# A change to a kernel

A Trainium2 kernel in raw Bass. Each change is traced through the code before it is run; then its result is given, and at the end why.

## The inputs

From the reference program:

~~~python
D_MODEL = 1024
BATCH = 1
SEQ = 512
DEPTH = 1
MLSTM_HEADS = 4
MLSTM_HEAD_DIM = D_MODEL // 8
MLSTM_WIDTH = MLSTM_HEADS * MLSTM_HEAD_DIM
HGRN_HEADS = 4
HGRN_HEAD_DIM = D_MODEL // 8
HGRN_WIDTH = HGRN_HEADS * HGRN_HEAD_DIM
MIX_WIDTH = MLSTM_WIDTH + HGRN_WIDTH
CONV_WIDTH = 4
MLSTM_CHUNK = 64
HGRN_CHUNK = 16
D_FF = ((8 * D_MODEL // 3 + 255) // 256) * 256
FFN_RESIDUAL_WEIGHT = 0.5
EPS = 1e-6
N_MOD = 9
M_NEG = -1e30
PROJ_SPLITS = [MLSTM_WIDTH, MLSTM_WIDTH, MLSTM_WIDTH, MLSTM_WIDTH, 2 * MLSTM_HEADS,
               HGRN_WIDTH, HGRN_WIDTH, HGRN_WIDTH, HGRN_WIDTH]
PROJ_WIDTH = sum(PROJ_SPLITS)
PROJ_IDX = list(np.cumsum(PROJ_SPLITS)[:-1])
DEPTH_2 = 2
N_MIXERS = 2
D_FF_2 = 4 * D_MODEL
NORM_EPS = 1e-6
GLA_HEADS = 4
GLA_DK = D_MODEL // 2 // GLA_HEADS
GLA_DV = D_MODEL // GLA_HEADS
GLA_GATE_RANK = 16
GLA_TAU = 16.0
GLA_CHUNK = 64
GLA_IN = 2 * GLA_HEADS * GLA_DK + 2 * D_MODEL + GLA_GATE_RANK
DIFF_HEADS = 8
DIFF_DV = 2 * DIFF_DH
Q_BLOCK = 128
def setup_inputs(seed=0):
    out = dict(first_inputs(seed))
    for name, value in second_inputs(seed + 1).items():
        if name != "x":
            out[name + "_2"] = value
    return out
def setup_inputs(seed=0):
    import zlib
    import numpy as np
    out = dict(_drawn_inputs(seed))
    spreads = {}
    factors = {'ffn1_pre_g': 4.922,
     'ffn1_post_g': 6.568,
     'mix_pre_g': 2.886,
     'mix_post_g': 3.35,
     'mlstm_conv_b': 64.0,
     'mlstm_norm_g': 20.392,
     'hgrn_lb_logits': 2.69,
     'hgrn_norm_g': 4.793,
     'ffn2_pre_g': 5.425,
     'ffn2_post_g': 7.495,
     'gla_b_a_2': 4.99,
     'gla_b_r_2': 8.0,
     'gla_norm_g_2': 5.782,
     'diff_lambda_2': 2.817,
     'diff_subln_g_2': 6.263}
    for name, (base, spread) in spreads.items():
        noise = np.random.default_rng([zlib.crc32(name.encode()), seed]).standard_normal(out[name].shape)
        drawn = base * np.exp(spread * noise) if base else spread * noise
        out[name] = __import__('jax').numpy.asarray(drawn.astype(out[name].dtype))
    for name, factor in factors.items():
        out[name] = (out[name] * factor).astype(out[name].dtype)
    return out
~~~

## The kernel

This version passes the check below. Parts that the changes do not touch are left out, as marked.

~~~python
import math
from collections import deque
from contextlib import ExitStack
import numpy as np
import concourse.bass as bass
from concourse import mybir
S = 512
D = 1024
# ... lines 9 to 19 stand in the diff
MAGIC = 12582912.0
# ... lines 21 to 27 stand in the diff
    ("diff_subln_g_2", 1), ("final_g_2", 8), ("mlstm_gate_b", 1), ("diff_lambda_2", 256),
]
IDENT, ONES, PERM, CAUS, CNEG, INVF_C, EPS_C, HPI_C, SEL_C, SEL_R, SEL_M, NCONST = \
# ... lines 31 to 37 left out
STARTS = [0, 512, 896, 1152]
def param_offsets():
    at, out = 0, {}
# ... lines 41 to 44 left out
def constants():
# ... lines 46 to 62 left out
    c[:, SEL_R + 15] = 1.0
    m = np.zeros((128, 7, 128), np.float32)
# ... lines 65 to 71 stand in the diff
        self.rehearsal = True
    def begin(self):
        self.rehearsal, self.count = False, {}
    def up(self, kind, *key, bank=None):
        if kind not in self.sem:
            self.sem[kind] = self.make("s_" + kind)
        n = self.count[kind] = self.count.get(kind, 0) + 1
        if self.rehearsal:
            assert (kind, key) not in self.at, (kind, key)
            self.at[kind, key] = n
            if bank is not None:
                self.emptied[bank] = (kind, key)
        assert self.at[kind, key] == n, (kind, key)
        return self.sem[kind], 1
    def on(self, kind, *key):
        if self.rehearsal:
            return None, 1
        return self.sem[kind], self.at[kind, key]
class Banks:
# ... lines 91 to 94 left out
        self.turn, self.before = deque(range(len(self.tiles))), {}
# ... lines 96 to 99 left out
        before, self.before[b], self.of[key] = self.before.get(b), key, b
        return self.tiles[b], before
    def let_go(self, key):
        self.turn.append(self.of[key])
    def at(self, *key):
        return self.tiles[self.of.get(key, 0)]
# ... lines 106 to 111 left out
    def wait_ge(self, sem, value):
        if sem is None:
            return
        if self.seen.get(sem.name, 0) < value:
            self.seen[sem.name] = value
            self.engine.wait_ge(sem, value)
class Rehearsal:
    def matmul(self, *operands, **settings):
        return self
# ... lines 121 to 132 left out
def plan(k, dram):
    lin, ada, marks = [], {}, {}
    def add_units(name, tag, i0, i1, width=1024):
# ... lines 136 to 138 left out
    def add(name, tag, width=1024):
# ... lines 140 to 150 left out
    for layer in range(2):
# ... lines 152 to 160 left out
        for g in range(4):
            add(f"{b}_up{g}", f"{b}_up{g}")
# ... lines 163 to 185 stand in the diff
    def count(self, tag):
        assert self.k.lin[self.u][2] == tag, (self.k.lin[self.u], tag)
        self.u += 1
        return self.u - 1
class Pe(Engine):
    def bank(self, *key, hold=False):
        tile, before = self.k.banks.take(key, hold)
        if before is not None and not self.sig.rehearsal:
            self.w.wait_ge(*self.sig.on(self.sig.emptied[before][0], *self.sig.emptied[before][1]))
        return tile
    def linear(self, tag, x, order=range(8), kts=None):
        w, sig, e, k = self.w, self.sig, self.e, self.k
        xh, xl, lo, st = x
        u = self.count(tag)
        out = self.bank("u", u)
        w.wait_ge(*sig.on("wlo", u))
        order = list(order if kts is None else range(kts))
# ... lines 203 to 209 stand in the diff
        c = slice(128 * kt, 128 * kt + 128)
        wh, wl = k.whi[:, u % NW, c], k.wlo[:, u % NW, c]
        e.matmul(out, wh, xh[:, kt, :], start=first, stop=False)
        e.matmul(out, wh, xl[:, kt, :], start=False, stop=False)
        mm = e.matmul(out, wl, xh[:, kt, :], start=False, stop=last)
        if last:
            mm.then_inc(*self.sig.up("lin", u))
    def pair(self, tags, x, hi, order=range(8), hook_at=None, hook=None):
        w, sig, e, k = self.w, self.sig, self.e, self.k
        xh, xl, lo, st = x
        us = [self.count(tag) for tag in tags]
        outs = [self.bank("u", u) for u in us]
        order = list(order)
        for kt in order:
            if kt == hook_at:
                hook()
            w.wait_ge(*sig.on(hi, *st, kt))
            for u, out in zip(us, outs):
                w.wait_ge(*sig.on("wlo", u))
# ... lines 229 to 231 left out
        for u, out in zip(us, outs):
            for kt in order:
                w.wait_ge(*sig.on(lo, *st, kt))
# ... lines 235 to 241 stand in the diff
        outs = [self.bank("t", self.u, j) for j in range(4)]
        for kp in range(4):
            u = self.count(tag)
            w.wait_ge(*sig.on("wlo", u))
            for j in range(4):
                for k2 in range(2):
                    kt = 2 * kp + k2
                    w.wait_ge(*sig.on(lo, *st, kt))
                    c, t = slice(512 * k2, 512 * k2 + 512), slice(128 * j, 128 * j + 128)
                    wh, wl = k.whi[:, u % NW, c], k.wlo[:, u % NW, c]
                    e.matmul(outs[j], xh[:, kt, t], wh, start=kt == 0, stop=False)
                    e.matmul(outs[j], xl[:, kt, t], wh, start=False, stop=False)
                    mm = e.matmul(outs[j], xh[:, kt, t], wl, start=False, stop=kt == 7)
# ... lines 255 to 273 stand in the diff
        if before is not None and not self.sig.rehearsal:
            self.w.wait_ge(*self.sig.on(self.sig.emptied[before][0], *self.sig.emptied[before][1]))
        for _ in range(n):
            self.e.matmul(out, self.k.ones, self.k.cst[:, 0:S], start=True, stop=True)
    def total(self, st, n, sq, first, last, *key):
        e, k = self.e, self.k
        out = k.banks.at("S", st) if not first else self.bank("S", st)
        for j in range(4):
            mm = e.matmul(out[0:4, 0:128], k.cst[:, SEL_R + 15 - j:SEL_R + 19 - j], sq[:, 128 * j:128 * j + 128],
                          start=first and j == 0, stop=last and j == 3)
        mm.then_inc(*self.sig.up("tot", st, n))
# ... lines 285 to 294 left out
    def spread(self, key, rows, row, n):
        e, k = self.e, self.k
        out = self.bank(*key)
        for j in range(4):
            mm = e.matmul(out[:, 128 * j:128 * j + 128],
# ... lines 300 to 302 left out
    def root(self, st, warm=2):
        if warm:
            self.warm(warm)
        self.w.wait_ge(*self.sig.on("rrow", st))
        self.spread(("R", st), self.k.total_row, 0, 4)
        if warm:
            self.warm(warm)
    def rows(self, out, row, sq, first, last):
        for j in range(4):
            r = row + j
            mm = self.e.matmul(out[0:16, 0:128], self.k.cst[:, SEL_R + 15 - r:SEL_R + 31 - r],
                               sq[:, 128 * j:128 * j + 128], start=first and j == 0, stop=last and j == 3)
        return mm
    def ffn(self, st, counts, gated):
        k = self.k
# ... lines 318 to 326 stand in the diff
            for n in range(NT):
                self.linear(f"{st}_dn{g}", a, kts=counts[g])
        up(0)
        for g in range(1, len(counts)):
            up(g)
# ... lines 332 to 337 stand in the diff
            out = self.bank("sc", st, h, n)
            for j in range(4):
                c = slice(128 * j, 128 * j + 128)
                mm = e.matmul(out[:, c], kk[:, h, c], q[:, h, c], start=True, stop=True)
            mm.then_inc(*sig.up("score", st, h, n))
# ... lines 343 to 347 left out
        for n, hh in enumerate(ALL_LEVELS):
            for h in range(4):
# ... lines 350 to 356 left out
                if hh == 128:
                    e.matmul(out[:, 0:128], kk[:, h, 0:128], q[:, h, 128:256], start=True, stop=True)
                    mm = e.matmul(out[:, 128:256], kk[:, h, 256:384], q[:, h, 384:512], start=True, stop=True)
                else:
                    e.matmul(out[:, 0:256], kk[:, h, 0:128], q[:, h, 256:512], start=True, stop=True)
                    mm = e.matmul(out[:, 256:512], kk[:, h, 128:256], q[:, h, 256:512], start=True, stop=True)
                mm.then_inc(*sig.up("score", st, h, n))
            bg()
    def mix_values(self, st, i, h, vals, col):
        w, sig, e, k = self.w, self.sig, self.e, self.k
# ... lines 367 to 370 left out
        at = 0
        for j in range(4):
            v = vals[:, j, col:col + 128]
            mm = e.matmul(out[:, 128 * j:128 * j + 128], v, attd[:, h, j, :], start=j == 0, stop=j == 3)
# ... lines 375 to 379 left out
    def mix(self):
        w, sig, e, k = self.w, self.sig, self.e, self.k
        y = (k.yhi, k.ylo, "ylo", ("mix",))
        self.pair(["mif", "hq"], y, "yhi")
        for _ in range(3):
            self.linear("hq", y)
        for _ in range(4):
# ... lines 387 to 389 left out
        todo = deque(range(10))
# ... lines 391 to 434 left out
        def outputs(h):
            X = k.Xs[h % 2]
# ... lines 437 to 493 left out
        for _ in range(6):
# ... lines 495 to 497 left out
        w, sig, e, k = self.w, self.sig, self.e, self.k
        y = (k.yhi, k.ylo, "ylo", ("gla",))
        self.pair(["ga", "gq"], y, "yhi")
        for _ in range(3):
# ... lines 502 to 509 left out
        for _ in range(2):
            self.tokens("gv", y)
        todo = deque(range(8))
# ... lines 513 to 539 left out
        for _ in range(6):
            self.linear("go", x)
        self.totals_end("gla")
    def diff(self):
        w, sig, e, k = self.w, self.sig, self.e, self.k
# ... lines 545 to 572 left out
        def values(s, h, i):
# ... lines 574 to 576 left out
            for j in range(i + 1):
                mm = e.matmul(out[:, 128 * i:128 * i + 128], k.dvals[:, j, 128 * h:128 * h + 128],
# ... lines 579 to 592 left out
        def spread(h):
# ... lines 594 to 599 left out
        for s in range(36):
# ... lines 601 to 608 left out
            if s < 26 and i % 2 == 0:
                u = self.count("dqk")
                out = self.bank("u", u)
                w.wait_ge(*sig.on("wlo", u))
                for kt in range(4):
                    self.three(out, u, kt, k.yhi, k.ylo, kt == 0, False)
# ... lines 615 to 621 stand in the diff
                h4, i4 = steps[s - 4]
# ... lines 623 to 635 left out
        for _ in range(6):
            self.linear("do", x)
        self.totals_end("diff")
    def program(self):
# ... lines 640 to 648 stand in the diff
        self.root("ffn1h")
        self.mix()
        self.root("mix")
# ... lines 652 to 665 left out
class Act(Engine):
# ... lines 667 to 669 left out
    def prep_to(self, u):
# ... lines 671 to 678 stand in the diff
                              k.ACT.Copy).then_inc(*self.sig.up("whi", n))
# ... lines 680 to 702 stand in the diff
    def square(self, kind, key, dst, src):
        self.e.activation(dst, src, self.k.ACT.Square).then_inc(*self.sig.up(kind, *key))
    def square_end(self, st, n, src):
# ... lines 706 to 710 left out
    def root(self, st):
        k = self.k
        self.w.wait_ge(*self.sig.on("tot", st, 7))
        self.w.wait_ge(k.s_cst, 16)
        self.e.activation(k.total_row, k.banks.at("S", st)[0:4, 0:128], k.ACT.Sqrt, bias=k.eps[0:4],
                          scale=1.0 / D).then_inc(*self.sig.up("rsq", st, bank=("S", st)))
    def rows_root(self, kind, key, row, bank):
        k = self.k
        self.e.activation(row, k.banks.at(*bank)[0:16, 0:128], k.ACT.Sqrt, bias=k.eps[0:16],
# ... lines 720 to 732 stand in the diff
        for n in range(NT):
# ... lines 734 to 739 left out
    def ffn(self, st, counts, gated):
        k, w, sig, e = self.k, self.w, self.sig, self.e
        fn = k.ACT.Silu if gated else k.ACT.Relu
        before = []
# ... lines 744 to 750 stand in the diff
                w.wait_ge(*sig.on("lin", u))
                if len(before) >= 4:
                    w.wait_ge(*sig.on("alo", *before[-4]))
                before.append((st, g, i))
# ... lines 755 to 761 stand in the diff
                if g >= 2 and i == 0:
                    w.wait_ge(*sig.on("lin", k.last[f"{st}_dn{g - 2}"]))
                e.activation(k.ahi[st][g % 2][:, i, :], buf, k.ACT.Copy).then_inc(*sig.up("ahi", st, g, i))
        def down(g):
            for n in range(NT):
# ... lines 767 to 771 left out
                if g == len(counts) - 1:
                    w.wait_ge(*sig.on("acc", st, g, n))
# ... lines 774 to 783 left out
        k, w, sig, e = self.k, self.w, self.sig, self.e
# ... lines 785 to 799 left out
    def mix(self):
        k, w, sig, e, F = self.k, self.w, self.sig, self.e, self.k.ACT
        w.wait_ge(*sig.on("lbd", 2))
        e.activation(k.lbc[:, 3:5, :], k.lbc[:, 1:3, :], F.Exp).then_inc(*sig.up("lbe"))
        gts, w1 = k.tm(0), k.tm(2)
        us = self.pair(["mif", "hq"])
        w.wait_ge(*sig.on("lin", us[0]))
# ... lines 807 to 815 stand in the diff
            w.wait_ge(*sig.on("lin", u))
            e.activation(k.hf[:, i, :], k.banks.at("u", u), F.Sigmoid).then_inc(*sig.up("hsig", i, bank=("u", u)))
        self.tokens("hi", "hvals", 0, lambda j: k.vals[:, j, :])
        todo = deque(range(10))
        def bg():
            i = todo.popleft() if todo else None
            if i == 0:
                bank = k.banks.at("gsel")
                w.wait_ge(*sig.on("gsel"))
                e.activation(w1[0:4, 0:S], bank[0:4, :], F.Abs).then_inc(*sig.up("gw", 0))
# ... lines 826 to 833 left out
            elif i is not None:
# ... lines 835 to 841 left out
                e.activation(k.mqk[:, c, :], k.mqk[:, c, :], F.Silu,
                             bias=k.pc("mlstm_conv_b", c)).then_inc(*sig.up("mqk", c))
# ... lines 844 to 907 left out
        us = self.pair(["wout", "wout"], mlstm_normed)
# ... lines 909 to 915 left out
        k, w, sig, e, F = self.k, self.w, self.sig, self.e, self.k.ACT
        us = self.pair(["ga", "gq"])
# ... lines 918 to 945 left out
        todo = deque(range(8))
# ... lines 947 to 975 left out
        us = self.pair(["go", "go"], lambda: heads_normed(1))
# ... lines 977 to 981 left out
    def diff(self):
        k, w, sig, e, F = self.k, self.w, self.sig, self.e, self.k.ACT
        us = self.pair(["dqk", "dqk"])
# ... lines 985 to 1010 left out
        for s in range(36):
            if s < 32:
# ... lines 1013 to 1017 left out
                for c in range(2):
                    e.activation(k.dp[:, s % 5, c, 0:wd], k.banks.at("ds", s, c)[:, 0:wd], F.Exp,
                                 bias=m[:, 2 + c:3 + c], scale=0.125, accum_out=m[:, 4 + c:5 + c]).then_inc(
# ... lines 1021 to 1051 left out
        us = self.pair(["do", "do"], last_normed)
        for n in range(NT):
            if n >= 2:
                self.unit("do")
            w.wait_ge(*sig.on("acc", "diff", 0, n))
            self.square_end("diff", n, k.h[:, n, :])
    def program(self):
# ... lines 1059 to 1071 stand in the diff
        self.mix()
        self.postnorm("mix")
        self.prenorm("ffn2", "mixh", 6)
# ... lines 1075 to 1082 left out
        self.prenorm("mlp1", "diff", 18)
        self.ffn("mlp1", [8] * 4, False)
        self.root("mlp1")
# ... lines 1086 to 1096 stand in the diff
            raw = k.raw[:, n % NRAW, :]
            if kind == "lin":
                for v in k.complete.get(what - 4, []):
                    self.need(v)
                width = k.lin[what][3]
                w.wait_ge(*sig.on("whi", what))
# ... lines 1103 to 1146 stand in the diff
        self.e.reciprocal(r, r).then_inc(*self.sig.up("rrow", st))
    def rows_root(self, kind, key, row, *ready):
        self.w.wait_ge(*self.sig.on(*ready))
        self.e.reciprocal(row, row).then_inc(*self.sig.up(kind, *key))
# ... lines 1151 to 1157 stand in the diff
        e.scalar_tensor_tensor(A, k.mod[:, 8 * v_scale:8 * v_scale + 8], 1.0, g, ALU.add,
                               ALU.mult).then_inc(*sig.up("coef", st))
        R = k.banks.at("R", sums)
        def scaled(n):
            e.scalar_tensor_tensor(k.tm(n)[:, 0:S], k.h[:, n, :], A[:, n:n + 1], R, ALU.mult, ALU.mult).then_inc(
                *sig.up("scaled", st, n, bank=("R", sums) if n == 7 else None))
        def low(n):
            w.wait_ge(*sig.on("yhi", st, n))
            e.scalar_tensor_tensor(k.ylo[:, n, :], k.tm(n)[:, 0:S], k.mod[:, 8 * v_shift + n:8 * v_shift + n + 1],
                                   k.f(k.yhi[:, n, :]), ALU.add, ALU.subtract).then_inc(*sig.up("ylo", st, n))
        w.wait_ge(*sig.on("spread", "R", sums))
        w.wait_ge(*sig.on("coef", st))
        scaled(0)
        self.need(v_shift)
        for n in range(1, 7):
            scaled(n)
        low(0)
# ... lines 1175 to 1180 stand in the diff
        self.root(st)
        self.need(v_gate)
        w.wait_ge(*sig.on("mod", v_gate))
        e.scalar_tensor_tensor(C, k.mod[:, 8 * v_gate:8 * v_gate + 8], half, g, ALU.mult,
                               ALU.mult).then_inc(*sig.up("coef", st + "h"))
        R = k.banks.at("R", st)
        w.wait_ge(*sig.on("spread", "R", st))
        w.wait_ge(*sig.on("coef", st + "h"))
# ... lines 1189 to 1197 left out
    def gated(self, st, g, n, u, v_gate):
        k, w = self.k, self.w
        self.need(v_gate)
        w.wait_ge(*self.sig.on("mod", v_gate))
        w.wait_ge(*self.sig.on("lin", u))
        self.e.scalar_tensor_tensor(
            k.h[:, n, :], k.banks.at("u", u), k.mod[:, 8 * v_gate + n:8 * v_gate + n + 1], k.h[:, n, :], k.ALU.mult,
            k.ALU.add).then_inc(*self.sig.up("acc", st, g, n, bank=("u", u)))
    def ffn(self, st, counts, gated, v_gate=None):
        k, w, sig, e, ALU = self.k, self.w, self.sig, self.e, self.k.ALU
        at = 0
        def up(g):
# ... lines 1210 to 1216 stand in the diff
                u = self.two.pop(0) if self.two else self.unit(tag)
                if gated:
                    u = self.two.pop(0) if self.two else self.unit(tag)
                    w.wait_ge(*sig.on("lin", u))
                w.wait_ge(*sig.on("hid", st, g, i))
                e.tensor_tensor(buf, buf, k.banks.at("u", u) if gated else buf, ALU.mult).then_inc(
                    *sig.up("hid2", st, g, i, bank=("u", u) if gated else None))
                w.wait_ge(*sig.on("ahi", st, g, i))
                e.tensor_tensor(k.alo[st][g % 2][:, i, :], buf, k.f(k.ahi[st][g % 2][:, i, :]),
                                ALU.subtract).then_inc(*sig.up("alo", st, g, i))
# ... lines 1227 to 1251 left out
    def decay(self, st, q, kk, fd, forget, bg):
        k, w, sig, e, ALU = self.k, self.w, self.sig, self.e, self.k.ALU
# ... lines 1254 to 1261 left out
        for n, hh in enumerate(ALL_LEVELS):
# ... lines 1263 to 1268 stand in the diff
                        *sig.up("attd", st, h, n, bank=("sc", st, h, n)))
                if hh == 256:
                    continue
# ... lines 1272 to 1282 left out
    def mix(self):
        k, w, sig, e, ALU = self.k, self.w, self.sig, self.e, self.k.ALU
# ... lines 1285 to 1300 left out
        for _ in range(3):
# ... lines 1302 to 1312 left out
        todo = deque(range(10))
# ... lines 1314 to 1356 left out
        def scored(h):
            W, X = k.Ws[h % 2], k.Xs[h % 2]
# ... lines 1359 to 1422 left out
        for _ in range(6):
            self.unit("wout")
    def gla(self):
        k, w, sig, e, ALU = self.k, self.w, self.sig, self.e, self.k.ALU
        self.pair(["ga", "gq"])
        for _ in range(3):
# ... lines 1429 to 1434 left out
        for _ in range(2):
            self.tokens("gv")
        todo = deque(range(8))
# ... lines 1438 to 1466 left out
        us = self.pair(["go", "go"], lambda: heads_normed(1))
        for n in range(NT):
            self.gated("gla", 0, n, us[n] if n < 2 else self.unit("go"), 11)
    def diff(self):
        k, w, sig, e, ALU = self.k, self.w, self.sig, self.e, self.k.ALU
# ... lines 1472 to 1569 left out
        us = self.pair(["do", "do"], last_normed)
        for n in range(NT):
# ... lines 1572 to 1580 stand in the diff
        self.mix()
        self.postnorm("mix", k.mix_out, pc("mix_post_g", 0, 8), 5, 1.0)
        self.prenorm("ffn2", "mixh", pc("ffn2_pre_g", 0, 8), 6, 7)
# ... lines 1584 to 1598 left out
class Pool(Engine):
    def squares(self, st):
        k, w, sig = self.k, self.w, self.sig
# ... lines 1602 to 1610 left out
        k, w, sig = self.k, self.w, self.sig
# ... lines 1612 to 1616 left out
        k, w, sig = self.k, self.w, self.sig
# ... lines 1618 to 1628 left out
    def program(self):
        k, w, sig, e, ALU = self.k, self.w, self.sig, self.e, self.k.ALU
# ... lines 1631 to 1650 left out
        for n in range(16):
# ... lines 1652 to 1658 left out
            e.tensor_tensor(dst, dst, x, ALU.add).then_inc(*sig.up("rope", n))
        self.squares("diff")
        self.squares("mlp1")
class Sp(Engine):
    def program(self):
# ... lines 1664 to 1685 stand in the diff
            if what == k.first["dqk"] + 2:
                w.wait_ge(*sig.on("ylo", "diff", 0))
                e.dma_start(k.tm(0)[:, 0:S].bitcast(k.i32), k.dram["pos"]).then_inc(k.s_pos, 16)
        for n in range(NT):
            w.wait_ge(*sig.on("final", n))
            e.dma_start(k.out[n], k.tm(n)[:, 0:S]).then_inc(k.s_out[n], 16)
        for n in range(NT):
            w.wait_ge(k.s_out[n], 16)
def build_program(nc, dram, out):
# ... lines 1695 to 1697 left out
    k.dram, k.out, k.i32 = dram, out, mybir.dt.int32
    k.ALU, k.ACT, k.AX = mybir.AluOpType, mybir.ActivationFunctionType, mybir.AxisListType
    k.f = lambda ap: ap.bitcast(fp32)
    with ExitStack() as ctx:
        def sb(name, shape, dt=fp32, stack=ctx):
            return stack.enter_context(nc.sbuf_tensor(name, shape, dt))
        def sem(name):
            return ctx.enter_context(nc.semaphore(name))
        k.h = sb("h_sb", [128, NT, S])
        k.yhi = sb("yhi", [128, NT, S], f32r)
        k.ylo = sb("ylo", [128, NT, S], f32r)
        k.raw = sb("raw", [128, NRAW, 1024])
        k.whi = sb("whi", [128, NW, 1024], f32r)
        k.wlo = sb("wlo", [128, NW, 1024], f32r)
        k.cst = sb("cst", [128, NCONST])
# ... lines 1713 to 1720 stand in the diff
        k.lamb = sb("lamb", [128, 8])
        tmps = sb("tmps", [128, NTMP, 516])
        k.tm = lambda i: tmps[:, i, :]
# ... lines 1724 to 1727 left out
        k.banks = Banks([ctx.enter_context(nc.psum_tensor(f"bank{i}", [128, S], fp32))[:, :] for i in range(8)])
# ... lines 1729 to 1770 left out
            k.dsm = sb("dsm", [128, 5, 8], fp32, s)
# ... lines 1772 to 1778 stand in the diff
        k.ones = k.cst[:, ONES:ONES + 128]
        k.one = k.cst[:, ONES:ONES + 1]
        k.eps = k.cst[:, EPS_C:EPS_C + 1]
        k.pc = lambda name, i=0, n=1, p=128: k.par[0:p, offs[name] + i:offs[name] + i + n]
        k.dgroups = (0, 0, 0, 0, 1, 1, 1, 2)
# ... lines 1784 to 1790 stand in the diff
        for part in (Pe, Act, Dve, Pool, Sp):
# ... lines 1792 to 1794 left out
        with nc.Block() as block:
            @block.tensor
            def _(e):
                Pe(k, e).program()
            @block.scalar
            def _(e):
                Act(k, e).program()
            @block.vector
            def _(e):
                Dve(k, e).program()
            @block.gpsimd
            def _(e):
                Pool(k, e).program()
            @block.sync
            def _(e):
                Sp(k, e).program()
def by_feature(w):
    k, n = w.shape
    return w.reshape(k // 128, 128, n // 128, 128).transpose(2, 1, 0, 3).reshape(n // 128, 128, k)
# ... lines 1814 to 1816 left out
def lay_out(x):
# ... lines 1818 to 1820 left out
    for name, n in PARAMS:
# ... lines 1822 to 1826 left out
        else:
            par[:, offs[name]:offs[name] + n] = a.reshape(n, 128).T
    d["par"] = par
    d["cst"], d["msk"] = constants()
# ... lines 1831 to 1838 stand in the diff
            c = slice(128 * sum(FFN_GROUPS[:g]), 128 * sum(FFN_GROUPS[:g + 1]))
            a, u = by_feature(gate[:, c]), by_feature(up[:, c])
            d[f"{b}_up{g}"] = np.stack([a, u], 1).reshape(-1, 128, 1024)
# ... lines 1842 to 1876 left out
    dram, feed = {}, {}
    for name, a in arrays.items():
        feed[f"in_{name}"] = a
        dram[name] = nc.dram_tensor(f"in_{name}", a.shape, mybir.dt.from_np(a.dtype), kind="ExternalInput").ap()
# ... lines 1881 to 1884 left out
~~~

## The check

Each version is built for the chip and then run in the instruction-level simulator with its race detector on. The run must end, and the outputs must be finite and agree with the reference within bounds. A version can fail by a data race, a semaphore race, a deadlock, NaN or inf, wrong values, a read of memory that it has not written, or a refusal by the build. The simulator fills memory that was never written with NaN and refuses most reads of bytes that still belong to an earlier tile. The race detector takes semaphore waits and drains, with what follows from them, as order. Queue order serves between TensorE's matmuls and transposes, except in the row-tile case below; on another engine it does not order a compute instruction's write after an earlier compute instruction's read, whatever the distance. It also counts as data races, when nothing orders them, two engines on one PSUM bank and 32-partition quadrant, reads included; two matmuls from different row tiles of one tiling mode into one bank and quadrant; and two Pool instructions in which different Q7 cores both read or both write the same 16 partitions, the cores being counted from each operand's start partition. A wait on an engine's compute instruction covers its earlier compute instructions. Most reads of SBUF or PSUM bytes last written under another tensor's name are refused, padding included.

## Change 1, to the kernel above

~~~diff
--- before.py
+++ after.py
@@ -9,11 +9,10 @@
 NT = D // 128
 EPS = 1e-6
 NRAW = 6
-NW = 3
+NW = 4
 NTMP = 8
 FFN_GROUPS = (8, 6, 8)
-NACC = 3
-ADA_PLAN = [((2, 4, 3, 5, 7, 6), None, "ffn1_up2"), ((8, 10, 9, 11, 13, 12), "ffn2_up0", "ffn2_up2"),
+ADA_PLAN = [((2, 4, 3, 5, 7, 6, 8), None, "ffn1_up2"), ((10, 9, 11, 13, 12), "ffn2_up0", "ffn2_up2"),
             ((14, 16, 15, 17, 19, 18), "mlp0_up0", "mlp0_up3"), ((20,), "mlp1_up0", "mlp1_up1")]
 BIG = 1e30
 LAMBDA_INIT = 0.8 - 0.6 * math.exp(-0.3)
@@ -21,7 +20,7 @@
 PI_A, PI_B, PI_C = 6.28125, 2029 / 2**20, 2 * math.pi - 6.28125 - 2029 / 2**20
 INV_FREQ = np.power(np.float32(500000.0), -np.arange(0, 16, 2, dtype=np.float32) / np.float32(16)).astype(np.float32)
 PARAMS = [
-    ("c", 8), ("c_2", 8), ("ada_b", 72), ("ada_b_2", 96), ("ffn1_pre_g", 8), ("ffn1_post_g", 8),
+    ("c", 8), ("ada_b", 72), ("ada_b_2", 96), ("ffn1_pre_g", 8), ("ffn1_post_g", 8),
     ("mix_pre_g", 8), ("mix_post_g", 8), ("mlstm_conv_w", 32), ("mlstm_conv_b", 8),
     ("mlstm_norm_g", 4), ("hgrn_lb_logits", 8), ("hgrn_norm_g", 4), ("ffn2_pre_g", 8),
     ("ffn2_post_g", 8), ("norm_g_2", 32), ("gla_b_a_2", 4), ("gla_b_r_2", 8), ("gla_norm_g_2", 2),
@@ -65,7 +64,7 @@
     for n, h in enumerate(LEVELS):
         s, t = i[:, None], i[None, :]
         m[:, n, :] = (s // (2 * h) == t // (2 * h)) & (s % (2 * h) < h) & (t % (2 * h) >= h)
-    return c, m.reshape(128, 896)
+    return c, m.reshape(128, 896).astype(np.uint8)
 class Signals:
     def __init__(self, make):
         self.make, self.sem, self.count, self.at, self.emptied = make, {}, {}, {}, {}
@@ -163,23 +162,27 @@
             if g:
                 add(f"{b}_dn{g - 1}", f"{b}_dn{g - 1}")
         add(f"{b}_dn3", f"{b}_dn3")
-    stream = [("ada", (v, kt)) for v in (1, 0) for kt in range(8)]
+    stream = []
+    for n in range(8):
+        stream += [("ada", (1, n)), ("vec", n)]
+        if n == 2:
+            stream += [("lin", u) for u in range(4)]
     for vs, start, end in ADA_PLAN:
-        todo = [(v, kt) for v in vs for kt in range(8)]
+        todo = [(v, n) for v in vs for n in range(8)]
         a, b = marks[start] if start else 0, marks[end]
         for n, x in enumerate(todo):
             ada.setdefault(a + n * (b - a) // len(todo), []).append(x)
     for n, u in enumerate(lin):
-        stream.append(("lin", n))
+        if n >= 4:
+            stream.append(("lin", n))
         stream += [("ada", x) for x in ada.get(n, [])]
     k.lin, k.stream = lin, stream
     k.complete, u = {}, -1
     for kind, what in stream:
         if kind == "lin":
             u = what
-        elif what[1] == 7 and u >= 0:
+        elif kind == "ada" and what[1] == 7 and what[0] != 1:
             k.complete.setdefault(u + 1, []).append(what[0])
-    k.vectors = [x[0] for kind, x in stream if kind == "ada" and x[1] == 0]
 class Engine:
     def __init__(self, k, e):
         self.k, self.e, self.w, self.sig, self.u = k, e, Once(e), k.sig, 0
@@ -203,7 +206,6 @@
         for kt in order:
             w.wait_ge(*sig.on(lo, *st, kt))
             self.three(out, u, kt, xh, xl, kt == order[0], kt == order[-1])
-        self.columns_after(u)
         return u
     def three(self, out, u, kt, xh, xl, first, last):
         e, k = self.e, self.k
@@ -235,7 +237,6 @@
                 mm = e.matmul(out, k.whi[:, u % NW, 128 * kt:128 * kt + 128], xl[:, kt, :], start=False,
                               stop=kt == order[-1])
             mm.then_inc(*sig.up("lin", u))
-            self.columns_after(u)
     def tokens(self, tag, x):
         w, sig, e, k = self.w, self.sig, self.e, self.k
         xh, xl, lo, st = x
@@ -255,19 +256,29 @@
                 if kp == 3 and j < 3:
                     mm.then_inc(*sig.up("tok", u - 3, j))
             mm.then_inc(*sig.up("lin", u))
-            self.columns_after(u)
-    def columns_after(self, u):
-        for v in self.k.complete.get(u, []):
-            self.columns(v)
-    def columns(self, v):
-        w, sig, e, k = self.w, self.sig, self.e, self.k
-        out = self.bank("mod", v)
-        w.wait_ge(*sig.on("ada", v, 7))
-        w.wait_ge(k.s_cst, 16)
-        acc = k.acc[:, k.vectors.index(v) % NACC, :]
-        for j in range(8):
-            mm = e.matmul(out[:, j:j + 1], acc[:, 128 * j:128 * j + 128], k.one, start=True, stop=True)
-        mm.then_inc(*sig.up("cols", v))
+    def four(self, tag, x, before):
+        w, sig = self.w, self.sig
+        xh, xl, lo, st = x
+        us = [self.count(tag) for _ in range(4)]
+        outs = [self.bank("u", u) for u in us]
+        for kt in range(NT):
+            before(kt)
+            w.wait_ge(*sig.on(lo, *st, kt))
+            for u, out in zip(us, outs):
+                w.wait_ge(*sig.on("wlo", u))
+                self.three(out, u, kt, xh, xl, kt == 0, kt == NT - 1)
+    def shift(self, n):
+        w, sig, k = self.w, self.sig, self.k
+        out = k.banks.at("shift", n % 3) if n >= 3 else self.bank("shift", n, hold=True)
+        if n >= 3:
+            w.wait_ge(*sig.on("mod0", n - 3))
+        slot, times = k.slot("vec", n)
+        w.wait_ge(k.s_raw[slot], 16 * times)
+        w.wait_ge(*sig.on("sil"))
+        for kt in range(8):
+            mm = self.e.matmul(out[:, n:n + 1], k.raw[:, slot, 128 * kt:128 * kt + 128], k.sil[:, kt:kt + 1],
+                               start=kt == 0, stop=kt == 7)
+        mm.then_inc(*sig.up("vec", n))
     def warm(self, n):
         out, before = self.k.banks.next()
         self.w.wait_ge(self.k.s_cst, 16)
@@ -318,9 +329,16 @@
         y = (k.yhi, k.ylo, "ylo", (st,))
         def up(g):
             tag, n = f"{st}_up{g}", counts[g] * (2 if gated else 1)
-            if g == 0:
+            done = 0
+            if st == "ffn1" and g == 0:
+                self.four(tag, y, self.shift_ahead)
+                for i in range(3):
+                    k.banks.let_go(("shift", i))
+                done = 4
+            elif g == 0:
                 self.pair([tag, tag], y, "yhi")
-            for _ in range(2 if g == 0 else 0, n):
+                done = 2
+            for _ in range(done, n):
                 self.linear(tag, y)
         def down(g):
             a = (k.ahi[st][g % 2], k.alo[st][g % 2], "alo", (st, g))
@@ -332,6 +350,9 @@
             down(g - 1)
         down(len(counts) - 1)
         self.totals_end(st)
+    def shift_ahead(self, n):
+        if n + 3 < NT:
+            self.shift(n + 3)
     def decay(self, st, q, kk, bg):
         w, sig, e, k = self.w, self.sig, self.e, self.k
         def scores(h, n):
@@ -615,7 +636,6 @@
             elif s < 26:
                 for kt in range(4, 8):
                     self.three(out, u, kt, k.yhi, k.ylo, False, kt == 7)
-                self.columns_after(u)
             while squares:
                 norm_columns(squares.popleft())
             if 0 <= s - 4 < 32:
@@ -640,9 +660,9 @@
         k = self.k
         self.w.wait_ge(k.s_cst, 16)
         self.totals("start", lambda n: n)
-        self.columns(1)
-        self.root("start")
-        self.columns(0)
+        for n in range(3):
+            self.shift(n)
+        self.root("start", 0)
         self.ffn("ffn1", FFN_GROUPS, True)
         self.root("ffn1")
         self.totals("ffn1h", lambda n: 4 + n % 4)
@@ -671,8 +691,9 @@
         k, w = self.k, self.w
         while self.ready <= min(u, len(k.lin) - 1):
             n = self.ready
-            width, slot = k.lin[n][3], k.place[n] % NRAW
-            w.wait_ge(k.s_raw[slot], 16 * (k.place[n] // NRAW + 1))
+            width = k.lin[n][3]
+            slot, times = k.slot("lin", n)
+            w.wait_ge(k.s_raw[slot], 16 * times)
             if n >= NW:
                 w.wait_ge(*self.sig.on("lin", n - NW))
             self.e.activation(k.whi[:, n % NW, 0:width], k.raw[:, slot, 0:width],
@@ -680,23 +701,23 @@
             self.ready += 1
     def unit(self, tag):
         u = self.count(tag)
-        self.prep_to(u + 2)
+        self.prep_to(u + NW - 1)
         return u
     def pair(self, tags, hook=None):
         us = [self.count(tag) for tag in tags]
-        self.prep_to(us[0] + 2)
+        self.prep_to(us[0] + NW - 1)
         if hook:
             hook()
-        self.prep_to(us[0] + 3)
+        self.prep_to(us[0] + NW)
         return us
     def tokens(self, tag, kind, first, dst):
         us = [self.count(tag) for _ in range(4)]
-        self.prep_to(us[0] + 4)
+        self.prep_to(us[0] + NW + 1)
         for j in range(4):
             self.w.wait_ge(*(self.sig.on("tok", us[0], j) if j < 3 else self.sig.on("lin", us[3])))
             self.e.activation(dst(j), self.k.banks.at("t", us[0], j), self.k.ACT.Copy).then_inc(
                 *self.sig.up(kind, first + j, bank=("t", us[0], j)))
-        self.prep_to(us[0] + 5)
+        self.prep_to(us[0] + NW + 2)
     def ready_root(self):
         self.w.wait_ge(self.k.s_cst, 16)
         self.e.activation(self.k.stat[:, 16:17], self.k.eps, self.k.ACT.Sqrt)
@@ -720,13 +741,22 @@
                           scale=k.row_scale[kind]).then_inc(*self.sig.up(kind, *key, bank=bank))
     def prenorm(self, st, sums, v_shift):
         k, w, sig = self.k, self.w, self.sig
-        self.prep_to(self.u + 2)
+        self.prep_to(self.u + NW - 1)
         self.root(sums)
         for n in range(NT):
             w.wait_ge(*sig.on("scaled", st, n))
             w.wait_ge(*sig.on("mod", v_shift))
             self.e.activation(k.yhi[:, n, :], k.tm(n)[:, 0:S], k.ACT.Identity,
                               bias=k.mod[:, 8 * v_shift + n:8 * v_shift + n + 1]).then_inc(*sig.up("yhi", st, n))
+    def first_norm(self):
+        k, w, sig = self.k, self.w, self.sig
+        self.root("start")
+        self.prep_to(3)
+        for n in range(NT):
+            w.wait_ge(*sig.on("scaled", "ffn1", n))
+            w.wait_ge(*sig.on("mod0", n))
+            self.e.activation(k.yhi[:, n, :], k.tm(n)[:, 0:S], k.ACT.Identity,
+                              bias=k.mod[:, n:n + 1]).then_inc(*sig.up("yhi", "ffn1", n))
     def postnorm(self, st):
         k, w, sig = self.k, self.w, self.sig
         self.root(st)
@@ -744,7 +774,10 @@
         def up(g):
             for i in range(counts[g]):
                 tag, first = f"{st}_up{g}", (g, i) == (0, 0)
-                if first:
+                if first and st == "ffn1":
+                    self.two = [self.count(tag) for _ in range(4)]
+                    self.prep_to(NW)
+                elif first:
                     self.two = self.pair([tag, tag])
                 u = self.two.pop(0) if self.two else self.unit(tag)
                 buf = k.tm(len(before) % 4)[:, 0:S]
@@ -755,7 +788,7 @@
                 e.activation(buf, k.banks.at("u", u), fn).then_inc(*sig.up("hid", st, g, i, bank=("u", u)))
                 if gated:
                     if self.two:
-                        self.two.pop(0)
+                        self.prep_to(self.two.pop(0) + NW - 1)
                     else:
                         self.unit(tag)
                 w.wait_ge(*sig.on("hid2", st, g, i))
@@ -807,9 +840,14 @@
         w.wait_ge(k.s_par, 16)
         e.activation(gts[0:8, 0:S], k.banks.at("u", us[0])[0:8, :], F.Identity,
                      bias=k.pc("mlstm_gate_b", 0, 1, 8)).then_inc(*sig.up("gts", bank=("u", us[0])))
+        w.wait_ge(*sig.on("ada", 8, 7))
+        e.dma_start(k.crow[:, :], k.dram["c_2"]).then_inc(k.s_c, 16)
         for i in range(4):
             u = self.unit("hq") if i else us[1]
             w.wait_ge(*sig.on("lin", u))
+            if i == 3:
+                w.wait_ge(k.s_c, 32)
+                e.activation(k.crow[:, :], k.crow[:, :], F.Silu).then_inc(*sig.up("crow", 1))
             e.activation(k.hq[:, i, :], k.banks.at("u", u), F.Silu).then_inc(*sig.up("qin", "mix", i, bank=("u", u)))
         for i in range(4):
             u = self.unit("hf")
@@ -1059,13 +1097,15 @@
         k, w, sig, e = self.k, self.w, self.sig, self.e
         e.dma_start(k.h[:, :, :], k.dram["x"]).then_inc(k.s_x, 16)
         w.wait_ge(k.s_par, 16)
-        e.activation(k.sil[:, 0:16], k.pc("c", 0, 16), k.ACT.Silu).then_inc(*sig.up("sil"))
+        e.activation(k.sil[:, 0:8], k.pc("c", 0, 8), k.ACT.Silu).then_inc(*sig.up("sil"))
+        w.wait_ge(k.s_c, 16)
+        e.activation(k.crow[:, :], k.crow[:, :], k.ACT.Silu).then_inc(*sig.up("crow", 0))
         w.wait_ge(k.s_x, 16)
         for n in range(NT):
             if n == 7:
                 self.ready_root()
             self.square("sq", ("start", n), k.tm(n)[:, 0:S], k.h[:, n, :])
-        self.prenorm("ffn1", "start", 0)
+        self.first_norm()
         self.ffn("ffn1", FFN_GROUPS, True)
         self.postnorm("ffn1")
         self.prenorm("mix", "ffn1h", 3)
@@ -1086,11 +1126,13 @@
 class Dve(Engine):
     def __init__(self, k, e):
         super().__init__(k, e)
-        self.pos, self.biased = 0, set()
+        self.pos, self.biased = 0, {0, 1}
     def prep_to(self, u):
         k, w, sig, e, ALU = self.k, self.w, self.sig, self.e, self.k.ALU
-        u = min(u, len(k.lin) - 1)
-        while self.pos <= k.place[u]:
+        self.prep_to_place(k.place["lin", min(u, len(k.lin) - 1)])
+    def prep_to_place(self, place):
+        k, w, sig, e, ALU = self.k, self.w, self.sig, self.e, self.k.ALU
+        while self.pos <= place:
             n = self.pos
             self.pos += 1
             kind, what = k.stream[n]
@@ -1103,44 +1145,40 @@
                 e.tensor_tensor(k.wlo[:, what % NW, 0:width], raw[:, 0:width], k.f(k.whi[:, what % NW, 0:width]),
                                 ALU.subtract).then_inc(*sig.up("wlo", what))
                 continue
-            v, kt = what
-            at = k.vectors.index(v)
-            acc = k.acc[:, at % NACC, :]
-            col = k.sil[:, kt:kt + 1] if v < 9 else k.sil[:, 8 + kt:9 + kt]
-            w.wait_ge(k.s_raw[n % NRAW], 16 * (n // NRAW + 1))
-            if kt == 0:
-                w.wait_ge(*sig.on("sil"))
-                if at >= NACC:
-                    w.wait_ge(*sig.on("cols", k.vectors[at - NACC]))
-                i = e.tensor_scalar(acc, raw, col, None, ALU.mult)
-            else:
-                w.wait_ge(*sig.on("ada", v, kt - 1))
-                i = e.scalar_tensor_tensor(acc, raw, col, acc, ALU.mult, ALU.add)
-            i.then_inc(*sig.up("ada", v, kt))
+            if kind == "ada":
+                self.ada(*what)
+    def ada(self, v, n):
+        k, w, sig = self.k, self.w, self.sig
+        slot, times = k.slot("ada", (v, n))
+        raw, at = k.raw[:, slot, :], 8 * v + n
+        w.wait_ge(k.s_raw[slot], 16 * times)
+        w.wait_ge(*sig.on("crow", 0 if v < 9 else 1))
+        self.e.scalar_tensor_tensor(raw, raw, 1.0, k.crow[:, :], k.ALU.mult, k.ALU.mult,
+                                    accum_out=k.mod[:, at:at + 1]).then_inc(*sig.up("ada", v, n))
     def need(self, v):
         if v in self.biased:
             return
         self.biased.add(v)
         k = self.k
         bias = k.pc("ada_b", 8 * v, 8) if v < 9 else k.pc("ada_b_2", 8 * (v - 9), 8)
-        self.w.wait_ge(*self.sig.on("cols", v))
+        self.w.wait_ge(*self.sig.on("ada", v, 7))
         self.w.wait_ge(k.s_par, 16)
-        self.e.tensor_tensor(k.mod[:, 8 * v:8 * v + 8], k.banks.at("mod", v)[:, 0:8], bias,
-                             k.ALU.add).then_inc(*self.sig.up("mod", v, bank=("mod", v)))
+        self.e.tensor_tensor(k.mod[:, 8 * v:8 * v + 8], k.mod[:, 8 * v:8 * v + 8], bias,
+                             k.ALU.add).then_inc(*self.sig.up("mod", v))
     def unit(self, tag):
         u = self.count(tag)
-        self.prep_to(u + 2)
+        self.prep_to(u + NW - 1)
         return u
     def pair(self, tags, hook=None):
         us = [self.count(tag) for tag in tags]
-        self.prep_to(us[0] + 2)
+        self.prep_to(us[0] + NW - 1)
         if hook:
             hook()
-        self.prep_to(us[0] + 3)
+        self.prep_to(us[0] + NW)
         return us
     def tokens(self, tag):
         us = [self.count(tag) for _ in range(4)]
-        self.prep_to(us[0] + 5)
+        self.prep_to(us[0] + NW + 2)
     def root(self, st):
         self.w.wait_ge(*self.sig.on("rsq", st))
         r = self.k.total_row
@@ -1151,7 +1189,7 @@
     def prenorm(self, st, sums, g, v_shift, v_scale):
         k, w, sig, e, ALU = self.k, self.w, self.sig, self.e, self.k.ALU
         A = k.coef[:, 0:8]
-        self.prep_to(self.u + 2)
+        self.prep_to(self.u + NW - 1)
         self.root(sums)
         self.need(v_scale)
         w.wait_ge(*sig.on("mod", v_scale))
@@ -1175,6 +1213,37 @@
         scaled(7)
         for n in range(1, 8):
             low(n)
+    def first_norm(self, g):
+        k, w, sig, e, ALU = self.k, self.w, self.sig, self.e, self.k.ALU
+        A, one = k.coef[:, 0:8], k.coef[:, 8:16]
+        w.wait_ge(k.s_par, 16)
+        e.tensor_scalar(one, k.pc("ada_b", 8, 8), 1.0, None, ALU.add).then_inc(*sig.up("bias1"))
+        self.prep_to_place(k.place["ada", (1, 2)])
+        self.root("start")
+        R = k.banks.at("R", "start")
+        def low(n):
+            w.wait_ge(*sig.on("yhi", "ffn1", n))
+            e.scalar_tensor_tensor(k.ylo[:, n, :], k.tm(n)[:, 0:S], k.mod[:, n:n + 1], k.f(k.yhi[:, n, :]), ALU.add,
+                                   ALU.subtract).then_inc(*sig.up("ylo", "ffn1", n))
+        for n in range(NT):
+            w.wait_ge(*sig.on("bias1"))
+            w.wait_ge(*sig.on("ada", 1, n))
+            e.scalar_tensor_tensor(A[:, n:n + 1], k.mod[:, 8 + n:9 + n], one[:, n:n + 1], g[:, n:n + 1], ALU.add,
+                                   ALU.mult).then_inc(*sig.up("coef", "ffn1", n))
+            w.wait_ge(*sig.on("vec", n))
+            e.tensor_tensor(k.mod[:, n:n + 1], k.banks.at("shift", n % 3)[:, n:n + 1], k.pc("ada_b", n),
+                            ALU.add).then_inc(*sig.up("mod0", n, bank=("shift", n % 3) if n >= 5 else None))
+            w.wait_ge(*sig.on("spread", "R", "start"))
+            w.wait_ge(*sig.on("coef", "ffn1", n))
+            e.scalar_tensor_tensor(k.tm(n)[:, 0:S], k.h[:, n, :], A[:, n:n + 1], R, ALU.mult, ALU.mult).then_inc(
+                *sig.up("scaled", "ffn1", n, bank=("R", "start") if n == 7 else None))
+            if n == 0:
+                self.prep_to(3)
+            if n + 3 < NT:
+                self.prep_to_place(k.place["ada", (1, n + 3)])
+            if n:
+                low(n - 1)
+        low(7)
     def postnorm(self, st, tile, g, v_gate, half):
         k, w, sig, e, ALU = self.k, self.w, self.sig, self.e, self.k.ALU
         C = k.coef[:, 8:16]
@@ -1210,7 +1279,10 @@
             nonlocal at
             for i in range(counts[g]):
                 tag, first = f"{st}_up{g}", (g, i) == (0, 0)
-                if first:
+                if first and st == "ffn1":
+                    self.two = [self.count(tag) for _ in range(4)]
+                    self.prep_to(NW)
+                elif first:
                     self.two = self.pair([tag, tag])
                 buf = k.tm(at % 4)[:, 0:S]
                 at += 1
@@ -1263,6 +1335,7 @@
             for h in range(4):
                 w.wait_ge(*sig.on("score", st, h, n))
                 if hh <= 64:
+                    w.wait_ge(k.s_msk, 16)
                     w.wait_ge(*sig.on("attd", st, h, n - 1))
                     e.copy_predicated(attd[:, h, :, :], bc(k.msk[:, n, :], 4, 1),
                                       d4(k.banks.at("sc", st, h, n))).then_inc(
@@ -1572,9 +1645,7 @@
             self.gated("diff", 0, n, us[n] if n < 2 else self.unit("do"), 17)
     def program(self):
         k, w, sig, e, pc = self.k, self.w, self.sig, self.e, self.k.pc
-        w.wait_ge(k.s_msk, 16)
-        e.tensor_copy(k.msk[:, :, :].rearrange("p n t -> p (n t)"), k.acc[:, NACC - 1, 0:896])
-        self.prenorm("ffn1", "start", pc("ffn1_pre_g", 0, 8), 0, 1)
+        self.first_norm(pc("ffn1_pre_g", 0, 8))
         self.ffn("ffn1", FFN_GROUPS, True)
         self.postnorm("ffn1", lambda n: k.yac["ffn1"][:, n, :], pc("ffn1_post_g", 0, 8), 2, 0.5)
         self.prenorm("mix", "ffn1h", pc("mix_pre_g", 0, 8), 3, 4)
@@ -1664,22 +1735,29 @@
         k, w, sig, e = self.k, self.w, self.sig, self.e
         e.dma_start(k.par[:, :], k.dram["par"]).then_inc(k.s_par, 16)
         e.dma_start(k.cst[:, :], k.dram["cst"]).then_inc(k.s_cst, 16)
-        e.dma_start(k.acc[:, NACC - 1, 0:896], k.dram["msk"]).then_inc(k.s_msk, 16)
+        e.dma_start(k.crow[:, :], k.dram["c"]).then_inc(k.s_c, 16)
         for n, (kind, what) in enumerate(k.stream):
             slot = n % NRAW
             if n >= NRAW:
                 kind0, what0 = k.stream[n - NRAW]
                 if kind0 == "lin":
                     w.wait_ge(*sig.on("wlo", what0))
+                elif kind0 == "vec":
+                    w.wait_ge(*sig.on("vec", what0))
                 else:
                     w.wait_ge(*sig.on("ada", *what0))
+            if kind == "vec":
+                e.dma_start(k.raw[:, slot, :], k.dram["ada_0"][what]).then_inc(k.s_raw[slot], 16)
+                continue
             if kind == "ada":
-                v, kt = what
-                src = k.dram["ada"][v, kt] if v < 9 else k.dram["ada_2"][v - 9, kt]
+                v, i = what
+                src = k.dram["ada"][v - 1, i] if v < 9 else k.dram["ada_2"][v - 9, i]
                 e.dma_start(k.raw[:, slot, :], src).then_inc(k.s_raw[slot], 16)
                 continue
             name, i, tag, width = k.lin[what]
             e.dma_start(k.raw[:, slot, 0:width], k.dram[name][i]).then_inc(k.s_raw[slot], 16)
+            if what == 4:
+                e.dma_start(k.msk[:, :, :].rearrange("p n t -> p (n t)"), k.dram["msk"]).then_inc(k.s_msk, 16)
             if what == k.first["ga"] + 2:
                 w.wait_ge(*sig.on("ylo", "gla", 0))
                 e.dma_start(k.tm(0)[0:16, 0:S], k.dram["a2"]).then_inc(k.s_a2, 16)
@@ -1713,8 +1791,8 @@
         k.msk = sb("msk", [128, 7, 128], u8)
         k.par = sb("par", [128, NP])
         k.mod = sb("mod", [128, 168])
-        k.acc = sb("acc", [128, NACC, 1024])
-        k.sil = sb("sil", [128, 16])
+        k.crow = sb("crow", [128, 1024])
+        k.sil = sb("sil", [128, 8])
         k.coef = sb("coef", [128, 16])
         k.stat = sb("stat", [128, 17])
         k.lbc = sb("lbc", [128, 8, 4])
@@ -1772,7 +1850,7 @@
         hidden("mlp1", [8] * 4)
         k.s_raw = [sem(f"s_raw{i}") for i in range(NRAW)]
         k.s_par, k.s_cst, k.s_x, k.s_msk = sem("s_par"), sem("s_cst"), sem("s_x"), sem("s_msk")
-        k.s_a2, k.s_pos = sem("s_a2"), sem("s_pos")
+        k.s_a2, k.s_pos, k.s_c = sem("s_a2"), sem("s_pos"), sem("s_c")
         k.s_out = [sem(f"s_out{n}") for n in range(NT)]
         k.sig = Signals(sem)
         k.ident = k.cst[:, IDENT:IDENT + 128]
@@ -1784,7 +1862,8 @@
         k.rope_q, k.rope_k = [2 * h for h in range(8)], [2 * h + 1 for h in range(8)]
         k.row_scale = {"hrsq": 1 / 128, "grsq": 1 / 256, "drsq": 1 / 128}
         plan(k, dram)
-        k.place = [n for n, x in enumerate(k.stream) if x[0] == "lin"]
+        k.place = {x: n for n, x in enumerate(k.stream)}
+        k.slot = lambda kind, what: (k.place[kind, what] % NRAW, k.place[kind, what] // NRAW + 1)
         tags = [x[2] for x in k.lin]
         k.first = {t: tags.index(t) for t in tags}
         k.last = {t: len(tags) - 1 - tags[::-1].index(t) for t in tags}
@@ -1831,8 +1910,11 @@
     d["x"] = x["x"][0].T.reshape(8, 128, S).transpose(1, 0, 2)
     d["pos"] = np.broadcast_to(x["positions_2"].reshape(1, S), (128, S))
     d["a2"] = x["gla_w_a2_2"][0]
-    d["ada"] = x["ada_w"][0].reshape(8, 128, 9, 1024).transpose(2, 0, 1, 3)
-    d["ada_2"] = x["ada_w_2"].reshape(2, 8, 128, 6, 1024).transpose(0, 3, 1, 2, 4).reshape(12, 8, 128, 1024)
+    w = x["ada_w"][0]
+    d["ada_0"] = by_feature(w[:, 0:1024])
+    d["ada"] = w[:, 1024:].T.reshape(8, 8, 128, 1024)
+    d["ada_2"] = x["ada_w_2"].transpose(0, 2, 1).reshape(12, 8, 128, 1024)
+    d["c"], d["c_2"] = (np.broadcast_to(x[name].reshape(1, D), (128, D)) for name in ("c", "c_2"))
     for b in ("ffn1", "ffn2"):
         gate, up, down = (x[f"{b}_w_{p}"][0] for p in ("gate", "up", "down"))
         for g in range(3):
~~~

### Trace

1. Inventory, in diff order.
   - Constants: `NW` 3 to 4, `NACC` gone, vector 8 moves to the first `ADA_PLAN` entry, `c_2` leaves `PARAMS`, and the mask becomes uint8.
   - `plan`: new stream head with `("vec", n)` items and lin 0..3 early. `complete` skips vector 1.
   - Pe: `columns` removed; `four`, `shift` and three held banks added; `root("start", 0)`.
   - Act: `slot`, prep distances, `first_norm`, a four-unit start of ffn1, `crow` loads and Silu.
   - Dve: `ada` as a row product with `accum_out` into `mod`, in-place bias, `first_norm`, `s_msk` wait in `decay`.
   - Sp: `crow`, `vec` and direct mask DMAs.
   - Buffers: `acc` out, `crow` in, `sil` 8 wide; `s_c`; `place` becomes a dict; new host layouts.

2. Space per partition. `whi` and `wlo` each grow 4096 bytes, so +8192. `acc` gives back 12288 and `crow` takes 4096. `sil` and `par` each shrink by 32. The net is -64 bytes, so space closes.

3. Layouts. `w[:, 1024:].T.reshape(8, 8, 128, 1024)` at `[v-1, n, p, k]` is W[k, 1024v+128n+p]. Multiplying by the `crow` row and summing gives feature 128n+p of vector v in `mod[:, 8v+n]`. `ada_2` transposes to 2x6144x1024, then 12x8x128x1024, which agrees with `v - 9`. For vector 0, `by_feature` puts w[128kt+p, 128n+m] at column 128kt+m. The matmul with `sil[:, kt]` contracts p and sums over kt, landing in `out[:, n]`. All are correct.

4. Does the stream head deadlock on six raw slots? Places: ada(1,0) 0, vec0 1, ada(1,1) 2, vec1 3, ada(1,2) 4, vec2 5, lin0..3 6..9, ada(1,3) 10, vec3 11, up to ada(1,7) 18, vec7 19.
   - Sp at 6..11 waits for ada(1,0), vec0, ada(1,1), vec1, ada(1,2), vec2. Dve performs the three adas before `self.root("start")`. Pe performs three shifts before its root. None needs a later DMA.
   - Sp at 12..15 waits for wlo0..3, made by `prep_to(3)` after scaled 0. Act has run its `prep_to(3)` before reading scaled 0, so whi0..3 exist.
   - Middle trip n=3: Dve waits vec3. Pe runs `shift(3)` in `before(0)`, needing only mod0 0 and place 11. Closed.
   - n=4 needs vec4, issued after kt=0, which needs ylo 0; `low(0)` ran in trip 1.
   - Last trip n=7: vec7 follows kt=3, which needs ylo 3 from trip 4. Place 19 waits vec4. Place 18, used by the ada prep of trip 4, waits ada(1,4), and place 17 waits vec3. All precede. No cycle.

5. Banks. Shifts 0..2 hold three banks. R is the newest of the five circulating banks, and `root("start", 0)` issues no warm after it. The four units should therefore take the other four, including S, emptied by rsq. R is needed until scaled 7, so taking it would deadlock; the order avoids that if `take` rotates as `turn` and `let_go` suggest (the lines are left out). Shift n+3 waits mod0 n before rewriting a bank Dve reads, so no bank collision. `start=kt == 0` clears the bank's bits only after the older column was consumed; the Trainium skill's PSUM page says bits, not data, are cleared. The emptied marks come at n=5, 6, 7 for banks 2, 0, 1: the last use of each. Closed.

6. First ffn1 units. `four` waits only ylo, but ylo waits yhi, so yhi is covered. Each unit has its own bank, and `three` raises lin at kt 7 in order 0..3. Act's `prep_to(NW)` waits lin 0 for whi slot 0. In i=1 Act calls `prep_to(3 + 3)`, while Dve has reached only lin4. Can raw for lin6 arrive? If the mark of `ffn1_up2` is its end, 52 (16+12+8+16), 56 adas over 52 units put five adas at 20..24, lin4 at 25, one ada at 26, lin5 at 27, one ada at 28, and lin6 at 29. Sp at 29 waits place 23, already done. It fits with room of two places. At i=2 both engines prep to 7, then 8. Closed under that mark; the marking line is left out.

7. Ring of four weights elsewhere. Whi n waits lin n-4, and wlo waits whi, so the overwrites are ordered. `unit` preps u+3, needing lin u-1; `pair` reaches us0+4, needing lin us0. `tokens` on Act goes to us0+5, then us0+6; Dve at us0+6 waits for Act's later whi. That whi needs lin us0+2 and the earlier wlo's, which exist. Each is the old distance plus one. Closed.

8. `crow`. Sp loads it (s_c 16), Act applies Silu in place, and Dve waits crow 0. The second DMA follows `w.wait_ge(*sig.on("ada", 8, 7))`. Vector 8 is last among v<9 in the stream, so that wait covers all readers, and through crow 0 the earlier Act write. It is processed before mix, so mix does not hang. s_c then reaches 32, waited before Silu and crow 1. Vectors from 10 begin behind the units of ffn2_up0, after that signal. No semaphore race: the second increment is issued after the wait for 16.

9. Dve operands. `scalar_tensor_tensor(raw, raw, 1.0, crow, mult, mult, accum_out=...)` has two SBUF tensors starting at partition 0, so no quadrant hazard. Does the accumulator sum, rather than multiply or add to stale data? The printed lines do not settle this form; a sum per instruction is the natural reading. It stays a residual risk. Writing in place is elementwise, and Sp waits ada before refilling. `need` waits ada v,7, covering the first seven columns, then adds the bias once because of `biased`. Vectors 0 and 1 are excluded by `{0, 1}` and handled in `first_norm` with (mod + ada_b + 1) * g.

10. Same-engine hazards. Coef n waits bias1 and ada 1,n; scaled waits coef; `low` waits yhi, which followed scaled and mod0. `coef[:, 8:16]` is rewritten in postnorm after the rsq wait, whose chain passes later Dve work. Act overwrites tm 0..3 only after a lin, which followed every ylo. Closed.

11. Mask. The DRAM array is uint8, the tile u8, and the DMA writes `k.msk` itself, so no foreign name. `decay` waits s_msk before `copy_predicated`. Host code after `lay_out` is partly left out; `pos` keeping int32 suggests dtypes survive. `c` is in dram under its own key, and `pc("c", 0, 8)` still exists.

12. Weighing. No certain fault was found. The riskiest new access is the held shift bank rewritten while Dve drains it, closed by `w.wait_ge(*sig.on("mod0", n - 3))`. Remaining doubts are the accumulator's meaning and the two-place margin in step 6. The forecast is a pass.

Verdict before the run: it passes the check (chance of passing: 83 in 100).

### Result

The version deadlocked.

~~~text
DeadlockException: Deadlock detected!
simulate(): machine quiescent with 32 timeline(s) still parked — deadlock:
  Core 0: SP waits for DVE, DVE waits for ACT, ACT waits for SP.
  Core 0: SP is stuck at I-18923 (DMACopy, kernel.py:1763): s_ylo (Sem199) is 32 and must be >= 33. DVE I-15747 (TensorScalarPtr, kernel.py:1204) would add 1, but comes 11 instructions after I-15732, where DVE is stuck; 47 more instructions would add to it
~~~

## Trying a fix

SP sits in `if what == k.first["ga"] + 2:`, before the `a2` DMA, where `s_ylo` is 32 and `sig.on("ylo", "gla", 0)` needs 33. With F = `k.first["ga"]`, only weights through F+2 have been issued. DVE I-15747 is `low(0)` of that prenorm, but `prenorm` first runs `self.prep_to(self.u + NW - 1)`. At `self.u` = F the new `NW = 4` makes that F+3, formerly F+2. DVE therefore waits for ACT's whi F+3, ACT for raw F+3, and SP issues it only after the ylo wait: the cycle reported. A repair must issue F+3 before that wait. Tying SP's guard to `NW - 1` keeps the four-slot prefetch, whereas shortening both prenorms would undo part of it. The `dqk` guard before `pos` has the same slip.

~~~diff
--- before.py
+++ after.py
@@ -1759,8 +1759,8 @@
             if what == 4:
                 e.dma_start(k.msk[:, :, :].rearrange("p n t -> p (n t)"), k.dram["msk"]).then_inc(k.s_msk, 16)
-            if what == k.first["ga"] + 2:
+            if what == k.first["ga"] + NW - 1:
                 w.wait_ge(*sig.on("ylo", "gla", 0))
                 e.dma_start(k.tm(0)[0:16, 0:S], k.dram["a2"]).then_inc(k.s_a2, 16)
-            if what == k.first["dqk"] + 2:
+            if what == k.first["dqk"] + NW - 1:
                 w.wait_ge(*sig.on("ylo", "diff", 0))
                 e.dma_start(k.tm(0)[:, 0:S].bitcast(k.i32), k.dram["pos"]).then_inc(k.s_pos, 16)
~~~

SP now issues weight F+3 before it waits, so ACT and DVE finish the prenorm's preparation and reach `low(0)`. Whi F+3 needs only lin F-1 of the preceding block. The pair's F+4 is prepared after the whole prenorm, and both DMAs still follow ylo 0, so `tm(0)` keeps its order. No space or count changes. The risk lies in fixed distances in left-out lines and in values or races that the deadlock hid; a pass remains more likely. Chance of passing: 79 in 100.

The patched version passed the check.

The pass bears out the guard edits as a pair, and they cure the fault. The prefetch of four stays; `a2` and `pos` are requested one unit later. The `dqk` hunk was not run alone, and nothing ran on a chip. "A repair must issue F+3 before that wait" is too strong: shortening both prenorm calls would also break the cycle. "Needs only lin F-1" omits `w.wait_ge(k.s_raw[slot], 16 * times)`.

## Why change 1 failed

A queue blocked on a wait issues nothing behind it, so no load demanded before a signal may stand behind the wait for that signal. The rule comes from the code: Sp is one in-order stream. Before the change `self.prep_to(self.u + 2)` asked for no unit beyond the one that Sp had issued before its wait. A chip would hang too; the Trainium skill's hang page lists an unsatisfiable set of semaphore waits as a cause.

The trace in hindsight. Step 7 is where it failed. It closed with "Each is the old distance plus one", checking only the four-slot weight ring, and treated raw data as always arriving. It left out `prenorm`, whose preparation comes before any ylo of that norm, and no step visited Sp's special waits. Step 4 tested Sp for deadlock only over the stream head, and step 6 only for the first ffn1 units.

The deciding lines were printed: the Sp hunk shows `if what == k.first["ga"] + 2:` with the ylo wait under it as unchanged context, and the `dqk` line stands in the kernel. Setting first + 2 beside first + 3 shows that Sp stops one unit short. Step 12's "No certain fault was found" missed that. The mark 52 and the places in step 6 recount correctly. Step 9 gives `(mod + ada_b + 1) * g` for vectors 0 and 1, but in `first_norm` it holds for vector 1 alone: vector 0 only gets its bias added. The accumulator doubt of steps 9 and 12 names no fault, and the patched version keeps that form and passes.

To carry over. When a prefetch depth constant changes, list every literal that encoded the old depth, waits in the loading queue included, and check that no load demanded before a signal is queued behind the wait for that signal.
